# A change to a kernel

A Trainium2 kernel in Tile. Each change is traced through the code before it is run; then its result is given, and at the end why.

## The inputs

From the reference program:

~~~python
D_MODEL = 1024
BATCH = 1
SEQ = 1024
DEPTH = 2
GRID_W = 64
CTX_LEN = 256
MLA_HEADS = 8
QK_NOPE = 64
QK_ROPE = 32
V_HEAD = 64
Q_LORA = 384
KV_LORA = 256
AXIS_ROPE = QK_ROPE // 2
ROPE_BASE = 10000.0
Q_BLOCK = 128
FNET_GROUPS = 4
FNET_GROUP_W = 64
FNET_W = FNET_GROUPS * FNET_GROUP_W
HYENA_W = 256
HYENA_CONV = 3
FILTER_EMB = 33
FILTER_ORDER = 64
DECAY_TARGET = 1e-2
FAST_DECAY_PCT = 0.3
SLOW_DECAY_PCT = 1.5
MLA_W = MLA_HEADS * V_HEAD
MIX_W = MLA_W + FNET_W + HYENA_W
OFF_Q = 0
OFF_KV = OFF_Q + Q_LORA
OFF_KR = OFF_KV + KV_LORA
OFF_F = OFF_KR + QK_ROPE
OFF_H = OFF_F + FNET_W
IN_W = OFF_H + 3 * HYENA_W
D_FF = 4 * D_MODEL
N_MOD = 6
EPS = 1e-6
kernel_name = "hymba_mla_fnet_hyena_dit_trunk"
_drawn_inputs = setup_inputs
def setup_inputs(seed: int = 0) -> dict:
    key = jax.random.key(seed)
    ks = jax.random.split(key, 26)
    def nrm(k, shape, scale):
        return jax.random.normal(k, shape, jnp.float32) * scale
    D = D_MODEL
    return {
        "x": nrm(ks[0], (BATCH, SEQ, D), 1.0),
        "c": nrm(ks[1], (BATCH, D), 1.0),
        "ctx": nrm(ks[2], (BATCH, CTX_LEN, D), 1.0),
        "c_ctx": nrm(ks[3], (D,), 1.0),
        "norm1_g": 1.0 + nrm(ks[4], (DEPTH, D), 0.05),
        "norm2_g": 1.0 + nrm(ks[5], (DEPTH, D), 0.05),
        "w_mod": nrm(ks[6], (DEPTH, D, N_MOD * D), 0.5 * D ** -0.5),
        "b_mod": nrm(ks[7], (DEPTH, N_MOD * D), 0.01),
        "w_in": nrm(ks[8], (DEPTH, D, IN_W), D ** -0.5),
        "q_norm_g": 1.0 + nrm(ks[9], (DEPTH, Q_LORA), 0.05),
        "kv_norm_g": 1.0 + nrm(ks[10], (DEPTH, KV_LORA), 0.05),
        "w_uq": nrm(ks[11], (DEPTH, Q_LORA, MLA_HEADS * (QK_NOPE + QK_ROPE)), Q_LORA ** -0.5),
        "w_ukv": nrm(ks[12], (DEPTH, KV_LORA, MLA_HEADS * (QK_NOPE + V_HEAD)), KV_LORA ** -0.5),
        "hy_conv_w": nrm(ks[13], (DEPTH, HYENA_CONV, 3 * HYENA_W), HYENA_CONV ** -0.5),
        "hy_conv_b": nrm(ks[14], (DEPTH, 3 * HYENA_W), 0.01),
        "hy_w1": nrm(ks[15], (DEPTH, FILTER_EMB, FILTER_ORDER), FILTER_EMB ** -0.5),
        "hy_b1": nrm(ks[16], (DEPTH, FILTER_ORDER), 0.1),
        "hy_freq": 1.0 + nrm(ks[17], (DEPTH, FILTER_ORDER), 0.05),
        "hy_w2": nrm(ks[18], (DEPTH, FILTER_ORDER, FILTER_ORDER), FILTER_ORDER ** -0.5),
        "hy_b2": nrm(ks[19], (DEPTH, FILTER_ORDER), 0.1),
        "hy_w3": nrm(ks[20], (DEPTH, FILTER_ORDER, 2 * HYENA_W), FILTER_ORDER ** -0.5),
        "hy_d": nrm(ks[21], (DEPTH, HYENA_W), 0.5),
        "w_out": nrm(ks[22], (DEPTH, MIX_W, D), MIX_W ** -0.5),
        "w_mlp1": nrm(ks[23], (DEPTH, D, D_FF), D ** -0.5),
        "w_mlp2": nrm(ks[24], (DEPTH, D_FF, D), D_FF ** -0.5),
        "final_norm_g": 1.0 + nrm(ks[25], (D,), 0.05),
    }
def setup_inputs(seed=0):
    import zlib
    import numpy as np
    out = dict(_drawn_inputs(seed))
    spreads = {}
    factors = {'ctx': 8.0,
     'c_ctx': 3.272,
     'norm1_g': 4.162,
     'q_norm_g': 8.0,
     'kv_norm_g': 8.0,
     'hy_conv_b': 8.0,
     'hy_w1': 4.009,
     'hy_b1': 8.0,
     'hy_freq': 8.0,
     'hy_w2': 3.535,
     'hy_b2': 8.0,
     'hy_w3': 3.245,
     'norm2_g': 4.78}
    for name, (base, spread) in spreads.items():
        noise = np.random.default_rng([zlib.crc32(name.encode()), seed]).standard_normal(out[name].shape)
        drawn = base * np.exp(spread * noise) if base else spread * noise
        out[name] = __import__('jax').numpy.asarray(drawn.astype(out[name].dtype))
    for name, factor in factors.items():
        out[name] = (out[name] * factor).astype(out[name].dtype)
    return out
~~~

## The kernel

This version passes the check below. Parts that the changes do not touch are left out, as marked.

~~~python
import math
from contextlib import ExitStack
import numpy as np
import concourse.bacc as _bacc
import concourse.bass as bass
import concourse.tile as _tile
from concourse import mybir
from concourse.bass_utils import run_bass_kernel_spmd
F32 = mybir.dt.float32
F32R = mybir.dt.float32r
BF16 = mybir.dt.bfloat16
AF = mybir.ActivationFunctionType
ALU = mybir.AluOpType
AX = mybir.AxisListType
PSUM = bass.MemoryType.PSUM
DEPTH = 2
D = 1024
SEQ = 1024
CTX = 256
TT = SEQ + CTX
ND = D // 128
HEADS = 8
EPS = 1e-6
CHUNKS = [(0, 512), (512, 1024), (1024, 1280)]
WRAW = 1024
KPOS = 258
# ... lines 27 to 32 stand in the diff
SWAP8 = [i ^ 8 for i in range(32)]
C_N1, C_N2, C_NF = 0, 16, 32
C_QG, C_KVG = 40, 46
C_BM = 50
C_CW, C_CB = 146, 182
C_HD = 194
C_FB1, C_FRQ, C_FB2 = 198, 199, 200
NCOLS = 201
def trunk(tc, a):
    nc = tc.nc
    V, S, G, T = nc.vector, nc.scalar, nc.gpsimd, nc.tensor
    with ExitStack() as top:
        P0 = top.enter_context(tc.tile_pool(name="P0", bufs=1))
        cols = P0.tile([128, NCOLS], F32, name="cols")
        ident = P0.tile([128, 128], F32, name="ident")
        ones = P0.tile([128, 128], F32, name="ones")
        epsc = P0.tile([128, 1], F32, name="epsc")
        modc = P0.tile([128, DEPTH, 2, 48], F32, name="modc")
        gsc = P0.tile([128, DEPTH, 2, 2, ND], F32, name="gsc")
        inorm = P0.tile([128, DEPTH, 2, 2], F32, name="inorm")
        acol = P0.tile([128, 20], F32, name="acol")
        nc.sync.dma_start(out=cols, in_=a["cols"])
        V.memset(ones, 1.0)
        V.memset(epsc, EPS)
        d_z = tc.dram_tile([2, 128, TT], F32, name="d_z")
        d_x0 = tc.dram_tile([2, 128, TT], F32, name="d_x0")
        d_cat = [tc.dram_tile([128, TT], F32, name=f"d_cat{k}") for k in range(8)]
        d_qr = [tc.dram_tile([2, 128, TT], F32, name=f"d_qr{i}") for i in range(2)]
        d_qk = [[tc.dram_tile([2, 128, TT], F32, name=f"d_qk{w}{pr}") for pr in range(4)] for w in range(2)]
        d_h2 = tc.dram_tile([128, TT], F32, name="d_h2")
# ... lines 63 to 68 stand in the diff
        banks = ["ps", 8]
        now = {}
        def tick():
            for g in list(background):
                g[2] += g[1]
                while g[2] >= 1.0 and g in background:
                    g[2] -= 1.0
                    if next(g[0][0], g) is g:
                        g[0].pop(0)
                        if not g[0]:
                            background.remove(g)
        def spawn(rate, *gens):
            channel = [list(gens), rate, 0.0]
            if gens:
                background.append(channel)
            return channel
        def join(channel, gen):
            channel[0].append(gen)
            if channel not in background:
                background.append(channel)
        def drain(gen):
            for _ in gen:
                pass
        def finish():
            while background:
                tick()
        ring = {"at": 0, "slots": []}
        def slots(*more):
            ring["slots"] = [(P0, "wr", 3)] * 3 + [m for m in more for _ in range(m[2])]
        slots()
        def nt(name, dt=F32, n=512):
            return P0.tile([128, n], dt, tag="nt", bufs=4, name=name)
        def wload(src, n, rows=128, shape=None):
            ring["at"] = (ring["at"] + 1) % len(ring["slots"])
            pool, tag, bufs = ring["slots"][ring["at"]]
            t = pool.tile([128, WRAW], F32, tag=tag, bufs=bufs, name="wr")
            dst = t[:rows, :n] if shape is None else t[:rows, :n].rearrange("p (t c) -> p t c", t=shape)
            nc.sync.dma_start(out=dst, in_=src)
            return t
        def wsplit(t, n):
            hi = P0.tile([128, 1024], F32R, tag="wh", bufs=2, name="wh")
            lo = P0.tile([128, 1024], F32R, tag="wl", bufs=2, name="wl")
            S.copy(hi[:, :n], t[:, :n])
            G.tensor_tensor(lo[:, :n], t[:, :n], hi[:, :n].bitcast(F32), op=ALU.subtract)
            return hi, lo
        def mm3(ps, lh, ll, rh, rl, first, last):
            T.matmul(ps, lhsT=lh, rhs=rh, start=first, stop=False)
            T.matmul(ps, lhsT=lh, rhs=rl, start=False, stop=False)
            T.matmul(ps, lhsT=ll, rhs=rh, start=False, stop=last)
        def split_ps(hi, lo, ps):
            S.copy(hi, ps)
            V.tensor_tensor(lo, ps, hi.bitcast(F32), op=ALU.subtract)
        def split_sb(hi, lo, src, eng=None):
            S.copy(hi, src)
            (eng or V).tensor_tensor(lo, src, hi.bitcast(F32), op=ALU.subtract)
        def load_crow(crow):
            nc.sync.dma_start(out=crow, in_=a["cvecb"])
            S.activation(crow, crow, AF.Silu)
        def modulation(l, crow, which, streams, load=None):
            for s in which:
                for j in range(ND):
                    n = s * ND + j
                    w = (load or wload)(a["wmod"][l, n], 1024)
                    for st in streams(s):
                        jk = nt("junk", BF16, 1024)
                        V.scalar_tensor_tensor(jk, w, 1.0, crow[:, st, :], op0=ALU.mult, op1=ALU.mult,
                                               accum_out=modc[:, l, st, n : n + 1])
                    yield
                for st in streams(s):
                    m = modc[:, l, st, s * ND : (s + 1) * ND]
                    V.tensor_tensor(m, m, cols[:, C_BM + 48 * l + s * ND : C_BM + 48 * l + (s + 1) * ND], op=ALU.add)
                    if s in (1, 4):
                        i = 0 if s == 1 else 1
                        g0 = (C_N1 if s == 1 else C_N2) + l * ND
                        V.scalar_tensor_tensor(gsc[:, l, st, i, :], m, 1.0, cols[:, g0 : g0 + ND], op0=ALU.add, op1=ALU.mult)
        def first_modulation(psp):
            ps = [psp.tile([128, 512], F32, tag="ps", name="psm") for _ in range(2)]
            for k in range(ND):
# ... lines 147 to 150 left out
            pt = psp.tile([128, 512], F32, tag="ps", name="psm")
# ... lines 152 to 157 left out
            p4 = pt[:, :16].rearrange("p (j t) -> p j t", t=2)
# ... lines 159 to 163 left out
        def xcol(xT, m, c0, c1):
            return xT[m][0][:, c0:c1] if c0 < SEQ else xT[m][1][:, c0 - SEQ : c1 - SEQ]
        def square_into(acc, x, tmp, first, eng=None):
# ... lines 167 to 169 left out
        def sums_by(acc, xs):
            def after(mg):
                for m in (2 * mg, 2 * mg + 1):
                    square_into(acc, xs[m], nt("sq")[:, : acc.shape[1]], m == 0)
            return after
        def rstd_diag(acc, n, dim, dg):
            m = n // 128
            ps = now["ps"].tile([128, 512], F32, tag="ps", name="psn")
            for i in range(m):
                T.matmul(ps[:, 2 * i : 2 * i + 2], lhsT=acc[:, i * 128 : i * 128 + 128], rhs=ones[:, :2], start=True, stop=True)
            c = P0.tile([128, 4], F32, tag="rc", bufs=2, name="rc")
            S.activation(c[:, :m], ps[:, 0 : 2 * m : 2], AF.Sqrt, bias=epsc, scale=1.0 / dim)
            V.reciprocal(c[:, :m], c[:, :m])
            V.tensor_tensor(dg.rearrange("p (m t) -> p m t", t=128), ident.unsqueeze(1).to_broadcast([128, m, 128]),
                            c[:, :m].unsqueeze(2).to_broadcast([128, m, 128]), op=ALU.mult)
        def rstd_rows(dg, n, r=None):
            pr = now["ps"].tile([128, 512], F32, tag="ps", name="psn")
            T.matmul(pr[:, :n], lhsT=ones, rhs=dg, start=True, stop=True)
            r = r if r is not None else nt("rstd")
            S.copy(r[:, :n], pr[:, :n])
            return r
        def norm_apply(l, i, xs, hs, st, r, js, share=False):
            n = xs[0].shape[1]
            for j in js:
# ... lines 194 to 196 left out
                hi, lo = hs[j]
# ... lines 198 to 206 left out
        def norm_gen(l, i, xT, c0, c1, hs, acc, dg):
            n = c1 - c0
            xs = [xcol(xT, j, c0, c1) for j in range(ND)]
            yield
            rstd_diag(acc, n, D, dg)
            for _ in range(2 if i == 1 else 1):
                yield
            r = rstd_rows(dg, n)
            norm_apply(l, i, xs, hs, 0 if c0 < SEQ else 1, r, range(4))
            yield
            norm_apply(l, i, xs, hs, 0 if c0 < SEQ else 1, r, range(4, ND))
            yield
        def norm_late(l, xT, c0, c1, hs):
            acc = nt("acc")[:, : c1 - c0]
            after = sums_by(acc, [xcol(xT, j, c0, c1) for j in range(ND)])
# ... lines 222 to 225 left out
        def final_sums(acc, xs, ps):
            add = sums_by(acc, xs)
            def after(mg):
                if mg < 3:
                    return add(mg)
                sq = [nt("sq")[:, : acc.shape[1]] for _ in range(2)]
                for s, x in zip(sq, xs[6:]):
                    S.activation(s, x, AF.Square)
                for i, s in enumerate((acc, *sq)):
                    T.matmul(ps, lhsT=ones, rhs=s, start=i == 0, stop=i == 2)
            return after
        def final_gen(xT, pool, acc, c0, c1, ps=None):
            n = c1 - c0
            if ps is None:
                for _ in range(1):
                    yield
                dg = nt("dg")[:, :n]
# ... lines 243 to 255 left out
        def new_h(pool, chunks):
            return [(c0, c1, [tuple(pool.tile([128, c1 - c0], F32R, name=f"h{u}{c0}_{j}") for u in "hl") for j in range(ND)], [])
                    for c0, c1 in chunks]
# ... lines 259 to 264 left out
        def sine_layers(pool, psp):
# ... lines 266 to 271 left out
            h2 = pool.tile([128, TT], F32, name="h2")
            def sines(lhs, src, cb, dst, n):
                ps = psp.tile([128, 512], F32, tag="ps", name="psf")
# ... lines 275 to 289 left out
        def filters(l, pool, psp):
            rows = slice(64 * l, 64 * l + 64)
            h2 = pool.tile([128, TT], F32, name="h2")
# ... lines 293 to 295 left out
            def filter_tile(t0, dd, acc, first):
# ... lines 297 to 312 left out
                hi, lo = (pool.tile([128, 512], F32R, tag="heho", bufs=10 if l == 0 else 8, name="heho") for _ in range(2))
# ... lines 314 to 385 left out
                        ce = pool.tile([128, 2, 2, 256], F32, tag="ce", bufs=1, name="ce")
# ... lines 387 to 418 left out
        def hyena_apply(l, stream, pool, psp):
            L, t0 = (SEQ, 0) if stream == 0 else (CTX, SEQ)
            R = 4 if L == SEQ else 1
# ... lines 422 to 550 left out
                ps = psp.tile([128, 512], F32, tag="ps", name="psa")
# ... lines 552 to 557 left out
            zh, zl = (pool.tile([1, FCH], F32R, name=f"z{u}") for u in "hl")
# ... lines 559 to 576 left out
                ps = psp.tile([128, 512], F32, tag="ps", name="psa")
# ... lines 578 to 615 left out
                    ps = psp.tile([128, 512], F32, tag="ps", name="psa")
# ... lines 617 to 646 left out
        def in_proj(l, h, pool, psp, open_fn, open_pq, close_h, open_heads):
# ... lines 648 to 654 left out
            def proj(what, chs):
                ws = [wsplit(wload(src, 8 * ncol), 8 * ncol) for src, ncol, _ in what]
                for c0, c1 in chs:
                    hs, todo = by[c0]
                    for g in todo:
                        drain(g)
                    for (wh, wl), (_, ncol, evac) in zip(ws, what):
                        ps = psp.tile([128, 512], F32, tag="ps", name="psi")
# ... lines 663 to 713 left out
            wk = P0.tile([128, ND, 2, 32], F32R, tag="wh", bufs=2, name="wk")
# ... lines 715 to 718 left out
            for c0, c1 in call:
                hs, todo = by[c0]
                for g in todo:
                    drain(g)
                n = c1 - c0
                ps = psp.tile([128, 512], F32, tag="ps", name="psi")
# ... lines 725 to 787 left out
                ps = psp.tile([128, 2, 256], F32, tag="ps", name="psv")
# ... lines 789 to 797 left out
            psr = psp.tile([128, 512], F32, tag="ps", name="psr")
# ... lines 799 to 809 left out
                    ps = psp.tile([128, 512], F32, tag="ps", name="psi")
# ... lines 811 to 848 left out
        def new_head(l, h, pool):
            Tq = SEQ if l == DEPTH - 1 else TT
            qk = [pool.tile([128, 2, TT], F32R, tag=f"qk{w}", bufs=2, name="qk") for w in range(2)]
            for w, te in ((0, Tq), (1, TT)):
                src = d_kr[:, :, :te] if w else d_qr[h // 4][:, 32 * (h % 4) : 32 * (h % 4) + 32, :te]
                nc.sync.dma_start(out=qk[w][64:96, :, :te].bitcast(F32), in_=src.rearrange("u p c -> p u c"))
            return qk
        def load_head(l, h, pool, heads, qk):
            if qk is None:
                qk = new_head(l, h, pool)
                rows = slice(64 * (h % 2), 64 * (h % 2) + 64)
# ... lines 860 to 867 left out
        def attention(l, heads, room, hpool, pools, psp, first):
            last = l == DEPTH - 1
# ... lines 870 to 872 left out
            def scores(h, q2, i):
# ... lines 874 to 881 left out
                P = pool.tile([128, TT], F32, tag="p", bufs=4, name="p")
# ... lines 883 to 894 left out
                ac, nac = acol[:, qt : qt + 1], acol[:, 10 + qt : 11 + qt]
# ... lines 896 to 911 left out
            def ptile(nb):
# ... lines 913 to 919 left out
                for _ in range(2):
                    at = shared["t"] = (shared.get("t", -1) + 1) % 7
                    p = pools[-1] if at >= 3 else pool
                    pair.append(p.tile([128, nb, 256], F32R, tag="pt4", bufs=3 if p is pool else 7 - 3, name="pt"))
# ... lines 924 to 981 left out
            for n in range(0, len(units), 2):
                h, q2, _ = units[n]
# ... lines 984 to 995 left out
        def resid(l, s, m, c0, c1, ps, xT):
            st = 0 if c0 < SEQ else 1
            g = modc[:, l, st, s * ND + m : s * ND + m + 1]
            x = xcol(xT, m, c0, c1)
            V.scalar_tensor_tensor(x, ps[:, : c1 - c0], g, x, op0=ALU.mult, op1=ALU.add)
        def half_k(l, s, wsrc, rhs, chs, xT, psp, w0=None, after=None):
            for mg in range(4):
                wh, wl = w0 if mg == 0 and w0 is not None else wsplit(wload(wsrc[mg], 1024), 1024)
                for c0, c1, cc in chs:
                    for u in range(2):
                        ps = psp.tile([128, 512], F32, tag="ps", name="pso")
                        for k in range(4):
                            ks = slice((u * 4 + k) * 128, (u * 4 + k + 1) * 128)
                            rh, rl = (x[:, c0 - cc : c1 - cc] for x in rhs[k][cc])
                            mm3(ps[:, : c1 - c0], wh[:, ks], wl[:, ks], rh, rl, k == 0, k == 3)
                        resid(l, s, 2 * mg + u, c0, c1, ps, xT)
                    if after is not None:
                        after(mg)
                    tick()
        def new_cat(l, pool):
            cself = [c for c in CHUNKS if c[0] < SEQ or l < DEPTH - 1]
            return [{c0: [pool.tile([128, c1 - c0], F32R, name=f"cat{k}_{c0}{u}") for u in range(2)] for c0, c1 in cself}
                    for k in range(4)]
        def load_cat(l, cat, k0):
            for k in range(4):
                for s0, s1 in ((0, SEQ),) if l == DEPTH - 1 else ((0, SEQ), (SEQ, TT)):
                    w = wload(d_cat[k0 + k][:, s0:s1], s1 - s0)
                    for c0 in cat[k]:
                        if s0 <= c0 < s1:
                            split_sb(*cat[k][c0], w[:, c0 - s0 : min(c0 + 512, s1) - s0])
                yield
        def split_cat(cat, raw):
            for k in range(4):
                for c0, (hi, lo) in cat[k].items():
                    split_sb(hi, lo, raw[k][:, c0 : c0 + hi.shape[1]])
        def load_x(l, xT):
            for m in range(ND):
                if l == 0:
                    for u, (s0, s1) in enumerate(((0, SEQ), (SEQ, TT))):
# ... lines 1035 to 1067 stand in the diff
                     pools[0].tile([128, CTX], F32, name=f"xC{j}") if l < DEPTH else None) for j in range(ND)]
        def pool_(name, side="left", space=None, bufs=1):
            kw = dict(name=name, bufs=bufs, reuse_waits="tile")
            if space is not None:
                kw["space"] = space
            else:
                kw["side"] = side
            return tc.tile_pool(**kw)
        def side_job(l, psp, xctx, xs, rctx, raw):
# ... lines 1077 to 1083 stand in the diff
            for k in range(4):
                t = pool.tile([128, TT], F32, name=f"raw{k}")
                nc.sync.dma_start(out=t[:, :te], in_=d_cat[4 + k][:, :te])
                raw.append(t)
            raw.append(wsplit(wload(a["wout"][l, 1, 0], 1024), 1024))
            yield
        both = lambda s: (0, 1)
        xctx = [ExitStack(), ExitStack()]
        hctx = ExitStack()
        xT = alloc_x(xctx, 0)
        pctx = ExitStack()
        h = []
        for l in range(DEPTH):
            last = l == DEPTH - 1
            cself = [c for c in CHUNKS if c[0] < SEQ] if last else CHUNKS
            qctx = ExitStack()
            cctx = ExitStack()
            sctx = ExitStack()
            banks[:] = ["ps", 8]
            if l == 0:
                now["ps"] = pctx.enter_context(pool_("psA", space=PSUM, bufs=8))
            with pctx:
                psp = now["ps"]
                if l == 0:
                    h = new_h(hctx.enter_context(pool_("PH0")), CHUNKS)
                    PCS = sctx.enter_context(pool_("PCS"))
                    with pool_("PN", "right") as PN, pool_("PF") as PF:
                        sines = sine_layers(PF, psp)
                        next(sines)
                        csil = PN.tile([128, ND, 2], F32, name="csil")
# ... lines 1114 to 1116 left out
                        slots((PN, "wr2", 3), (P0, "wh", 2), (P0, "wl", 2))
                        load_x(0, xT)
                        spawn(0.4, sines)
                        rs = [PN.tile([128, c1 - c0], F32, name=f"r{c0}") for c0, c1 in CHUNKS]
                        def first_rstd(i):
                            c0, c1 = CHUNKS[i]
                            dg = nt("dg")[:, : c1 - c0]
                            rstd_diag(rs[i], c1 - c0, D, dg)
                            rstd_rows(dg, c1 - c0, rs[i])
                        crow = PCS.tile([128, 2, 1024], F32, name="crow")
                        for i, (r, (c0, c1, hs, _)) in enumerate(zip(rs, h)):
                            for j in range(ND):
                                square_into(r, xcol(xT, j, c0, c1), nt("sq")[:, : c1 - c0], j == 0, G)
                                tick()
                            if i == 0:
                                load_crow(crow)
                                spawn(0.4, first_modulation(psp))
                                spawn(0.4, modulation(0, crow, (0,), both))
# ... lines 1135 to 1139 left out
                        slots()
                        for r, (c0, c1, hs, _) in zip(rs, h):
                            norm_apply(0, 0, [xcol(xT, j, c0, c1) for j in range(ND)], hs, 0 if c0 < SEQ else 1, r, range(ND), True)
                    xctx[1].close()
                    xctx[0].close()
                else:
                    xctx[1].close()
                PT = qctx.enter_context(pool_(f"PT{l}", "right"))
                if l == 0:
                    PCW = sctx.enter_context(pool_("PCW"))
                    def mod_load(src, n):
                        t = PCW.tile([128, WRAW], F32, tag="wr2", bufs=2, name="wm")
                        nc.sync.dma_start(out=t, in_=src)
                        return t
                    spawn(1.15, modulation(0, crow, (2, 4, 3, 5), both, mod_load))
                def open_fn():
                    return cctx.enter_context(pool_(f"PFN{l}", "right"))
                def open_pq():
                    cctx.close()
                    sctx.close()
                    return qctx.enter_context(pool_(f"PQ{l}", "right"))
                heads, room, actx, hpool = {}, {}, ExitStack(), []
                def open_heads():
                    hpool.append(actx.enter_context(pool_(f"PQK{l}")))
                    room.update((h, new_head(l, h, hpool[0])) for h in range(2))
                    load_head(l, 0, hpool[0], heads, room[0])
                    return room
                last_pair = in_proj(l, h, PT, psp, open_fn, open_pq, hctx.close, open_heads)
# ... lines 1168 to 1174 stand in the diff
                def first():
                    yield from last_pair(psp)
# ... lines 1177 to 1183 stand in the diff
            psp = now["ps"] = pctx.enter_context(pool_(f"psC{l}", space=PSUM, bufs=8))
            PEc = ExitStack()
            with pool_(f"PD{l}") as pool:
                slots((pool, "wr2", 4))
                cat = new_cat(l, pool)
                split_cat(cat, raw)
                rctx.close()
                cat2 = new_cat(l, PEc.enter_context(pool_(f"PE{l}", "right")))
                spawn(0.7, load_cat(l, cat2, 0))
                half_k(l, 2, a["wout"][l, 1], cat, chs, xT, psp, raw[4])
# ... lines 1194 to 1226 stand in the diff
                        for c0, c1, cc in ((0, 512, 0), (512, 768, 512), (768, 1024, 512)):
                            acc = fp.tile([128, c1 - c0], F32, name=f"facc{c0}")
                            xs = [xcol(xT, j, c0, c1) for j in range(ND)]
                            ps = psp.tile([128, 512], F32, tag="ps", name="psn")[:, : c1 - c0] if c1 == SEQ else None
                            half_k(l, 5, a["w2"][l, 7], us, [(c0, c1, cc)], xT, psp,
                                   after=sums_by(acc, xs) if ps is None else final_sums(acc, xs, ps))
                            join(norms, final_gen(xT, fp, acc, c0, c1, ps))
                        finish()
                        return
                    h.extend(new_h(hctx.enter_context(pool_(f"PH{l+1}")), CHUNKS))
                    with pool_("PRM") as pool:
                        room = [pool.tile([128, 512], F32, name=f"nm{i}") for i in range(3)]
                        for i, (c0, c1, hs, todo) in enumerate(h):
                            if c0 >= SEQ:
                                half_k(l, 5, a["w2"][l, 7], us, [(c0, c1, c0)], xT, psp)
                                g = norm_late(l + 1, xT, c0, c1, hs)
                                todo.append(g)
                                join(norms, g)
                                continue
                            acc, dg = room[i], room[2]
                            half_k(l, 5, a["w2"][l, 7], us, [(c0, c1, c0)], xT, psp,
                                   after=sums_by(acc, [xcol(xT, j, c0, c1) for j in range(ND)]))
                            for j in range(ND):
                                nc.sync.dma_start(out=d_xs[j, :, c0:c1], in_=xcol(xT, j, c0, c1))
                            g = norm_gen(l + 1, 0, xT, c0, c1, hs, acc, dg)
                            todo.append(g)
                            join(norms, g)
# ... lines 1254 to 1260 stand in the diff
        pctx.close()
def _parts(t):
    t = np.ascontiguousarray(t, np.float32)
    def f32r(v):
        u = v.view(np.uint32).astype(np.uint64)
        return ((u + 2047 + ((u >> 12) & 1)) >> 12 << 12).astype(np.uint32).view(np.float32)
    hi = f32r(t)
    return np.ascontiguousarray(np.concatenate([hi, f32r(t - hi)], -1))
def _tables():
    f32 = np.float32
    t = {}
    j = np.arange(256)
    b = np.arange(256)
    ft = np.zeros((128, 4, 2, 2, 256))
    it = np.zeros((128, 4, 2, 2, 256))
    for r in range(4):
        ang = np.pi * (((2 * b[None, :] + 1) * (4 * j[:, None] + r)) % 4096) / 2048.0
        for cs, fn in enumerate((np.cos, np.sin)):
# ... lines 1279 to 1284 left out
    for g in range(4):
        w = 2 * np.pi * ((np.arange(64)[:, None] * np.arange(33)[None, :]) % 64) / 64.0
        for u, sign in enumerate((1.0, -1.0)):
# ... lines 1288 to 1319 left out
    lo = math.log(1e-2) / 1.5
    hi = math.log(1e-2) / 0.3
    deltas = np.abs(np.linspace(lo, hi, 256)).astype(f32)
    for L, zk, dk in ((1024, "zemb", "decay"), (256, "zembc", "decayc")):
# ... lines 1324 to 1328 left out
        R = 4 if L == 1024 else 1
# ... lines 1330 to 1335 left out
def pack(x, c, ctx, c_ctx, norm1_g, norm2_g, w_mod, b_mod, w_in, q_norm_g, kv_norm_g, w_uq, w_ukv, hy_conv_w, hy_conv_b,
# ... lines 1337 to 1370 left out
    ks = np.array([(g, k) for g in range(4) for k in range(1, 32)] + [(g, 0) for g in range(4)])
# ... lines 1372 to 1375 left out
    o["w1"] = A(np.stack([np.stack([ktiles(w_mlp1[l][:, 128 * i : 128 * i + 128]) for i in range(32)]) for l in range(DEPTH)])).reshape(DEPTH, 32, 128, 1024)
    w2 = w_mlp2.reshape(DEPTH, 8, 4, 128, 4, 2, 128)
# ... lines 1378 to 1384 left out
    cc = np.zeros((128, NCOLS), np.float32)
# ... lines 1386 to 1394 left out
    hs = [2, 4, 3, 5, 0, 1]
# ... lines 1396 to 1415 left out
~~~

## The check

Each version is built for the chip and then run in the instruction-level simulator with its race detector on. The run must end, and the outputs must be finite and agree with the reference within bounds. A version can fail by a data race, a semaphore race, a deadlock, NaN or inf, wrong values, a read of memory that it has not written, or a refusal by the build. The simulator fills memory that was never written with NaN and refuses most reads of bytes that still belong to an earlier tile. Tile gives a tile its slot at its first write; tiles of one tag take their slots in the order in which the code first writes them, while other ready work may be reordered; a deadlock over slots is found when the kernel is built. The race detector takes semaphore waits and drains, with what follows from them, as order. Queue order serves between TensorE's matmuls and transposes, except in the row-tile case below; on another engine it does not order a compute instruction's write after an earlier compute instruction's read, whatever the distance. It also counts as data races, when nothing orders them, two engines on one PSUM bank and 32-partition quadrant, reads included; two matmuls from different row tiles of one tiling mode into one bank and quadrant; and two Pool instructions in which different Q7 cores both read or both write the same 16 partitions, the cores being counted from each operand's start partition. A wait on an engine's compute instruction covers its earlier compute instructions. Most reads of SBUF or PSUM bytes last written under another tensor's name are refused, padding included.

## Change 1, to the kernel above

~~~diff
--- before.py
+++ after.py
@@ -27,6 +27,7 @@
 FCH = 260
 INV2PI = float(np.float32(1.0 / (2.0 * math.pi)))
 MAGIC = 12582912.0
+AHEAD = 4
 PI_C1 = 6.28125
 PI_C2 = float(np.float32(2.0 * math.pi - PI_C1))
 PI_F = 3.14159250259
@@ -63,6 +64,9 @@
         d_kr = tc.dram_tile([2, 32, TT], F32, name="d_kr")
         d_xs = tc.dram_tile([8, 128, SEQ], F32, name="d_xs")
         d_v = tc.dram_tile([10, 128, 512], F32, name="d_v")
+        d_x2 = [tc.dram_tile([128, TT], F32, name=f"d_x2{m}") for m in range(ND)]
+        d_u = [tc.dram_tile([128, TT], F32, name=f"d_u{m}") for m in range(32)]
+        d_s1 = [tc.dram_tile([128, 512], F32, name=f"d_s1{m}") for m in range(AHEAD)]
         d_kh = {(l, s): tc.dram_tile([2, 128, 2048 if s == 0 else 512], F32, name=f"d_kh{l}{s}")
                 for l, s in ((0, 0), (0, 1), (1, 0))}
         background = []
@@ -1035,33 +1039,153 @@
                         nc.sync.dma_start(out=xT[m][u], in_=a["xin"][:, m, s0:s1])
                 else:
                     nc.sync.dma_start(out=xT[m][0], in_=d_xs[m])
-        def mlp(l, xT, h, pool, psp, last_passes):
-            chunks = [(c0, c1, c0) for c0, c1, _, _ in h]
+        def norm_blocks(l, xs0, xs1, ops, acc, dg, sh4):
+            shift = lambda j: modc[:, l, 0, 3 * ND + j : 3 * ND + j + 1]
+            gain = lambda j: gsc[:, l, 0, 1, j : j + 1]
+            def scaled(j, x, r):
+                V.scalar_tensor_tensor(x, x, gain(j), r, op0=ALU.mult, op1=ALU.mult)
+            def parts(name, k, j, x):
+                hi, lo = ops[name][k]
+                S.activation(hi, x, AF.Identity, bias=shift(j))
+                V.scalar_tensor_tensor(lo, x, shift(j), hi.bitcast(F32), op0=ALU.add, op1=ALU.subtract)
+            def rows(acc):
+                rstd_diag(acc, 512, D, dg)
+                for _ in range(2):
+                    yield
+                return rstd_rows(dg, 512)
+            def first(acc):
+                yield
+                r = yield from rows(acc)
+                for j in range(ND):
+                    scaled(j, xs0[j], r)
+                    parts("b11" if j < 4 else "b21", j % 4, j, xs0[j])
+                    if j % 2:
+                        yield
+            def second(acc):
+                yield
+                r = yield from rows(acc)
+                V.tensor_tensor(sh4, modc[:, l, 0, 3 * ND + 4 : 3 * ND + 8], modc[:, l, 0, 3 * ND : 3 * ND + 4], op=ALU.subtract)
+                for k in range(4):
+                    scaled(4 + k, xs1[4 + k], r)
+                    parts("b22", k, 4 + k, xs1[4 + k])
+                    if k % 2:
+                        yield
+                for k in range(4):
+                    scaled(k, xs1[k], r)
+                    t = nt("t1")
+                    V.tensor_tensor(t, xs1[k], xs0[k], op=ALU.subtract)
+                    split_sb(*ops["t1"][k], t, G)
+                    yield
+                    t3 = nt("t3")
+                    V.scalar_tensor_tensor(t3, xs1[4 + k], sh4[:, k : k + 1], xs1[k], op0=ALU.add, op1=ALU.subtract)
+                    split_sb(*ops["t3"][k], t3, G)
+                    t2 = nt("t2")
+                    V.scalar_tensor_tensor(t2, xs1[4 + k], shift(4 + k), t, op0=ALU.add, op1=ALU.subtract)
+                    split_sb(*ops["t2"][k], t2, G)
+                    yield
+                    t4 = nt("t4")
+                    V.scalar_tensor_tensor(t4, xs0[4 + k], shift(4 + k), t2, op0=ALU.add, op1=ALU.subtract)
+                    split_sb(*ops["t4"][k], t4, V)
+                    yield
+            return first(acc[0]), second(acc[1])
+        def up(l, ops, hx, opening, psp, chain):
+            def prod(w, at, name):
+                ps = psp.tile([128, 512], F32, tag="ps", name="psm")
+                for k in range(4):
+                    ks = slice(at + k * 128, at + k * 128 + 128)
+                    mm3(ps, w[0][:, ks], w[1][:, ks], *ops[name][k], k == 0, k == 3)
+                return ps
+            pool = None
+            def room(name):
+                return nt(name) if pool is None else pool.tile([128, 512], F32, tag="c", bufs=6, name=name)
+            def out(c, m, t0):
+                n = c.shape[1]
+                S.activation(c, c, AF.Square)
+                nc.sync.dma_start(out=d_u[m][:, t0 : t0 + n], in_=c)
+            def block(m, t0, x, y):
+                c = room("c")
+                V.tensor_tensor(c, x, y, op=ALU.add)
+                S.activation(c, c, AF.Relu)
+                out(c, m, t0)
+            def context(w, m):
+                if hx is None:
+                    return
+                ps = psp.tile([128, 512], F32, tag="ps", name="psm")[:, :CTX]
+                for k in range(ND):
+                    mm3(ps, w[0][:, k * 128 : k * 128 + 128], w[1][:, k * 128 : k * 128 + 128], *hx[k], k == 0, k == ND - 1)
+                c = room("c")[:, :CTX]
+                S.activation(c, ps, AF.Relu)
+                out(c, m, SEQ)
+            def top(j, raw):
+                w = wsplit(raw, 1024)
+                p1 = prod(w, 0, "b11")
+                p2 = prod(w, 512, "b21")
+                s1 = room("s1")
+                S.copy(s1, p1)
+                block(2 * j, 0, s1, p2)
+                context(w, 2 * j)
+                return s1
+            for j in range(AHEAD):
+                nc.sync.dma_start(out=d_s1[j], in_=top(j, wload(a["w1"][l, 2 * j], 1024)))
+                for _ in range(4):
+                    tick()
+            for g in chain:
+                drain(g)
+            pool = opening()
+            slots((pool, "wr2", 2))
+            for j in range(16):
+                A1, A2 = (wload(a["w1"][l, 2 * j + u], 1024) for u in range(2))
+                a11, a12, a21, a22 = A1[:, :512], A1[:, 512:], A2[:, :512], A2[:, 512:]
+                if j < AHEAD:
+                    s1 = room("s1")
+                    nc.sync.dma_start(out=s1, in_=d_s1[j])
+                else:
+                    s1 = top(j, A1)
+                r41, r32 = (pool.tile([128, 1024], F32, tag="ws", bufs=2, name="ws") for _ in range(2))
+                G.tensor_tensor(r41[:, 512:], a21, a22, op=ALU.add)
+                V.tensor_tensor(r32[:, 512:], r41[:, 512:], a11, op=ALU.subtract)
+                V.tensor_tensor(r41[:, :512], a12, r32[:, 512:], op=ALU.subtract)
+                V.tensor_tensor(r32[:, :512], a11, a21, op=ALU.subtract)
+                w = wsplit(r41, 1024)
+                p3 = prod(w, 0, "b22")
+                p5 = prod(w, 512, "t1")
+                tick()
+                w = wsplit(r32, 1024)
+                p7 = prod(w, 0, "t3")
+                p6 = prod(w, 512, "t2")
+                V.tensor_tensor(s1, s1, p6, op=ALU.add)
+                u3 = room("u3")
+                V.tensor_tensor(u3, s1, p7, op=ALU.add)
+                V.tensor_tensor(s1, s1, p5, op=ALU.add)
+                block(2 * j + 1, 512, u3, p5)
+                block(2 * j, 512, s1, p3)
+                tick()
+                w = wsplit(A2, 1024)
+                p4 = prod(w, 512, "t4")
+                block(2 * j + 1, 0, u3, p4)
+                context(w, 2 * j + 1)
+                tick()
+        def down(l, xT, chunks, pools, psp, last_passes):
+            def load(hc):
+                us = []
+                for j in range(4):
+                    u = {c0: tuple(pools[hc % 2].tile([128, c1 - c0], F32R, tag=f"u{c1 - c0}", bufs=16 if c1 - c0 == 512 else 8,
+                                             name=f"u{x}") for x in "hl") for c0, c1, _ in chunks}
+                    for s0, s1 in ((0, SEQ), (SEQ, TT)):
+                        here = sorted(c0 for c0 in u if s0 <= c0 < s1)
+                        if here:
+                            w = wload(d_u[hc * 4 + j][:, s0:s1], s1 - s0)
+                            for c0 in here:
+                                hi, lo = u[c0]
+                                split_sb(hi, lo, w[:, c0 - s0 : c0 - s0 + hi.shape[1]], G if c0 == 0 else V)
+                    us.append(u)
+                return us
+            us = load(0)
             for hc in range(8):
-                us = [{} for _ in range(4)]
-                for js in ((0, 1), (2, 3)) if hc == 0 else ((j,) for j in range(4)):
-                    ws = {j: wsplit(wload(a["w1"][l, hc * 4 + j], 1024), 1024) for j in js}
-                    todo = [(j, c) for c in h[:-1] for j in js] + [(j, h[-1]) for j in js]
-                    for j, (c0, c1, hs, gens) in todo:
-                        for g in gens:
-                            drain(g)
-                        wh, wl = ws[j]
-                        n = c1 - c0
-                        ps = psp.tile([128, 512], F32, tag="ps", name="psm")
-                        for k in range(ND):
-                            mm3(ps[:, :n], wh[:, k * 128 : k * 128 + 128], wl[:, k * 128 : k * 128 + 128], hs[k][0], hs[k][1],
-                                k == 0, k == ND - 1)
-                        r = nt("rl")
-                        S.activation(r[:, :n], ps[:, :n], AF.Relu)
-                        V.scalar_tensor_tensor(r[:, :n], ps[:, :n], 0.0, r[:, :n], op0=ALU.max, op1=ALU.mult)
-                        uh = pool.tile([128, n], F32R, tag=f"u{n}", bufs=16 if n == 512 else 8, name="uh")
-                        ul = pool.tile([128, n], F32R, tag=f"u{n}", bufs=16 if n == 512 else 8, name="ul")
-                        split_sb(uh, ul, r[:, :n])
-                        us[j][c0] = (uh, ul)
-                        tick()
+                now_, us = us, load(hc + 1) if hc < 7 else None
                 if hc < 7:
-                    half_k(l, 5, a["w2"][l, hc], us, chunks, xT, psp)
-            last_passes(us)
+                    half_k(l, 5, a["w2"][l, hc], now_, chunks, xT, psp)
+            last_passes(now_)
         def alloc_x(ctx, l):
             pools = [c.enter_context(pool_(f"P{u}{l}", "right")) for c, u in zip(ctx, ("XC", "X"))]
             return [(pools[1].tile([128, SEQ], F32, name=f"xT{j}"),
@@ -1077,7 +1201,9 @@
             with pool_(f"PHY{l}", "right") as pool:
                 for stream in range(1 if l == DEPTH - 1 else 2):
                     yield from hyena_apply(l, stream, pool, psp)
-            xs[:] = alloc_x(xctx, l + 1)
+            pools = [c.enter_context(pool_(f"P{u}F{l}", "right")) for c, u in zip(xctx, ("X", "XC"))]
+            xs[:] = [(pools[0].tile([128, SEQ], F32, name=f"xT{j}"),
+                      pools[1].tile([128, CTX], F32, name=f"xC{j}") if l < DEPTH - 1 else None) for j in range(ND)]
             load_x(l, xs)
             te = SEQ if l == DEPTH - 1 else TT
             pool = rctx.enter_context(pool_(f"PR{l}", "right"))
@@ -1168,7 +1294,7 @@
                 slots()
             banks[:] = ["pa", 3]
             octx, xctx = xctx, [ExitStack(), ExitStack()]
-            rctx = ExitStack()
+            rctx, fctx = ExitStack(), [ExitStack(), ExitStack()]
             xT, raw = [], []
             with pool_(f"psB{l}", space=PSUM) as psp, pool_(f"PAT{l}") as pool, ExitStack() as more:
                 pools = [pool]
@@ -1177,7 +1303,7 @@
                     qctx.close()
                     octx[0].close()
                     pools.append(more.enter_context(pool_(f"PAU{l}")))
-                    spawn(0.72 if last else 0.88, side_job(l, psp, xctx, xT, rctx, raw))
+                    spawn(0.72 if last else 0.88, side_job(l, psp, fctx, xT, rctx, raw))
                 attention(l, heads, room, hpool[0], pools, psp, first())
             actx.close()
             chs = [(c0, c1, c0) for c0, c1 in cself]
@@ -1194,33 +1320,58 @@
                 finish()
                 slots()
             PMc = ExitStack()
+            PB = PMc.enter_context(pool_(f"PB{l}"))
+            operand = lambda p, name: [tuple(p.tile([128, 512], F32R, name=f"{name}{u}{k}") for u in "hl") for k in range(4)]
+            ops = {name: operand(PB, name) for name in ("b11", "b21")}
             PM = PMc.enter_context(pool_(f"PM{l}"))
-            h2 = new_h(PM, cself if last else cself[2:] + cself[:2])
-            crow = PM.tile([128, 2, 1024], F32, name="crow")
-            norms = spawn(1)
-            halves = [(c0, c1, cc, hs, todo) for cc, ce, hs, todo in h2
-                      for c0, c1 in (((cc, cc + 256), (cc + 256, ce)) if last and cc else ((cc, ce),))]
-            for i, (c0, c1, cc, hs, todo) in enumerate(halves):
-                acc, dg = (crow[:, i % 2, u * 512 : u * 512 + c1 - c0] for u in range(2))
-                part = [tuple(x[:, c0 - cc : c1 - cc] for x in p) for p in hs]
-                half_k(l, 2, a["wout"][l, 0], cat2, [(c0, c1, cc)], xT, psp,
-                       after=sums_by(acc, [xcol(xT, j, c0, c1) for j in range(ND)]))
-                g = norm_gen(l, 1, xT, c0, c1, part, acc, dg)
-                todo.append(g)
+            hx = None if last else new_h(PM, CHUNKS[2:])[0][2]
+            acc = [PM.tile([128, 512], F32, name=f"nacc{i}") for i in range(2)]
+            dg = PM.tile([128, 512], F32, name="ndg")
+            sh4 = PM.tile([128, 4], F32, name="sh4")
+            norms = norm_blocks(l, [x[0][:, :512] for x in xT], [x[0][:, 512:] for x in xT], ops, acc, dg, sh4)
+            todo = ([] if last else [(CHUNKS[2], acc[1], norm_gen(l, 1, xT, SEQ, TT, hx, acc[1][:, :CTX], dg[:, :CTX]))]) + \
+                [(CHUNKS[i], acc[i], norms[i]) for i in range(2)]
+            for (c0, c1), ac, g in todo:
+                add = sums_by(ac[:, : c1 - c0], [xcol(xT, j, c0, c1) for j in range(ND)])
+                def after(mg, c0=c0, c1=c1, add=add):
+                    add(mg)
+                    for j in (2 * mg, 2 * mg + 1):
+                        nc.sync.dma_start(out=d_x2[j][:, c0:c1], in_=xcol(xT, j, c0, c1))
+                half_k(l, 2, a["wout"][l, 0], cat2, [(c0, c1, c0)], xT, psp, after=after)
                 spawn(1, g)
             PEc.close()
+            fctx[1].close()
+            PT = PMc.enter_context(pool_(f"PT{l}"))
+            ops.update({name: operand(PT, name) for name in ("b22", "t1", "t3", "t2", "t4")})
+            wctx = ExitStack()
+            def opening():
+                fctx[0].close()
+                return wctx.enter_context(pool_(f"PA{l}", "right"))
+            up(l, ops, hx, opening, psp, [g for _, _, g in todo])
+            slots()
+            wctx.close()
+            PMc.close()
+            xT = alloc_x(xctx, l + 1 if not last else DEPTH)
+            uctx = ExitStack()
             with pool_(f"PU{l}", "right") as pool:
+                pools = [uctx.enter_context(pool_(f"PV{l}")), pool]
+                for m in range(ND):
+                    for x, (s0, s1) in zip(xT[m], ((0, SEQ), (SEQ, TT))):
+                        if x is not None:
+                            nc.sync.dma_start(out=x, in_=d_x2[m][:, s0:s1])
                 if not last:
+                    crow = pools[0].tile([128, 2, 1024], F32, name="crow")
                     def late_modulation():
                         for _ in range(3):
                             yield
                         load_crow(crow)
                         yield from modulation(1, crow, (1, 0, 2, 4, 3, 5), lambda s: (0, 1) if s < 2 else (0,))
-                    spawn(0.45, late_modulation())
+                    spawn(2.0, late_modulation())
                 h = []
                 def last_passes(us):
                     finish()
-                    PMc.close()
+                    slots()
+                    uctx.close()
                     norms = spawn(1)
                     if last:
                         fp = hctx.enter_context(pool_("PFO"))
@@ -1254,7 +1405,8 @@
                         for _, _, _, todo in h[:-1]:
                             for g in todo:
                                 drain(g)
-                mlp(l, xT, h2, pool, psp, last_passes)
+                slots((pools[0], "wr2", 3))
+                down(l, xT, chs, pools, psp, last_passes)
         hctx.close()
         xctx[1].close()
         xctx[0].close()
~~~

### Trace

1. Hunks in the diff's order.
- `AHEAD = 4`, with new DRAM tiles `d_x2`, `d_u` and `d_s1`.
- `mlp` is replaced by `norm_blocks`, `up` and `down`. These use PSUM tag "ps" and P0 tag "nt" (4 bufs). They add pool tags "c" (6), "ws" (2), "wr2" (2) and `u512`/`u256`.
- `side_job` opens the X pool first and XC second, into `fctx`.
- `xctx` and `fctx` are separated at the attention stage.
- The second-norm section now has pools PB, PM, PT and PA. The half_k calls spill x to `d_x2`, then `up` runs, and x is reloaded into `alloc_x` for `down`.
- The late modulation rate becomes 2.0, and its `crow` sits in PV.

2. Is the algebra right? Let A = W with a11, a12, a21, a22, and let B be the normalised x.
- `r41[:, 512:]` = a21+a22 = S1. `r32[:, 512:]` = S1-a11 = S2. `r41[:, :512]` = a12-S2 = S4. `r32[:, :512]` = a11-a21 = S3.
- T1 = B12-B11, where the shifts cancel. T2 = B22-T1. T3 = B22-B12 uses `sh4`, the difference of the shifts. T4 = B21-T2.
- Products: p3 = S4·B22, p5 = S1·T1, p7 = S3·T3, p6 = S2·T2, p4 = a22·T4.
- Results: C12 = P1+P6+P5+P3, C22 = P1+P6+P7+P5, C21 = P1+P6+P7+P4, C11 = P1+P2.
- These are the seven-product identities with T4 taken as B21-T2, so `block(2 * j + 1, 0, u3, p4)` has the right sign. The algebra holds.

3. Are the operands legal? Each `V.tensor_tensor` that takes PSUM pairs one PSUM input with SBUF: `s1, p6`, `s1, p7`, `u3, p5` and `s1, p3`. The Trainium skill's PSUM page allows one PSUM tensor input to a VectorE instruction, and no line here has two. The G operations, namely the sum of a21 and a22 and the lo parts, use SBUF only. No fault here.

4. Does space hold during `up` with PT open and X not yet closed, at l=0?
- P0: small tiles about 3104 B, wr 12288, wh 8192, wl 8192, nt 8192, in all 39968.
- PB: 2·4·2·2048 = 32768.
- PM: hx 16384, acc and dg 6144, sh4 32, in all 22560.
- PT: 5·4·2·2048 = 81920.
- X: 32768.
- The total is 209984. The SBUF page gives about 208 KiB usable, which is 212992, so it fits by about 3000 B on the printed tiles. PA later needs 8192+12288+8192 = 28672 in place of X's 32768.

5. Pool nesting. `fctx` holds X first and XC second, both on the right. PR is closed before PE opens, then PEc, `fctx[1]` and, inside `opening`, `fctx[0]` are closed. That is last in, first out. At that point every norm generator has been drained, and `xs0`/`xs1` are not read afterwards. The context x sits in XC, which `fctx[1].close()` releases. Its generator has had two half_k calls, eight ticks, and `norm_gen` with i=1 ends on its sixth `next`. Its reads are already issued.

6. Who writes `ops["b11"]` and `ops["b21"]` before the first read? The only writer is `parts("b11" if j < 4 else "b21", ...)` inside `first`. The first reader is `p1 = prod(w, 0, "b11")` in `top`, called from the AHEAD loop in `up`. Ticks have to be counted, since `first` advances only through `tick` or `drain`.

7. At l=0 the `todo` order is context, block 0, block 1.
- `half_k` on (0,512): 4 ticks, then `spawn(1, first)`.
- `half_k` on (512,1024): one tick for each of mg = 0..3, so 4 ticks in all. At rate 1 each tick gives exactly one `next`, because `g[2]` goes from 0 to 1 and back to 0.
- `next` 1 stops at the opening `yield`. `next` 2 runs `rstd_diag` and stops at the first yield of `range(2)`. `next` 3 stops at the second. `next` 4 gets `r` from `rstd_rows`, handles j=0 and j=1, and stops at `if j % 2: yield`.

After the fourth tick only b11[0] and b11[1] have writers. b11[2] and b11[3] come at `next` 5, and b21[0..3] at `next` 6 and 7.

8. Does anything between there and `top(0)` advance the generator? The lines are `spawn(1, g)`, `PEc.close()`, `fctx[1].close()`, opening PT, `ops.update(...)` and `up(...)`. `up` defines closures and goes straight to `top(j, wload(a["w1"][l, 2 * j], 1024))`. `wload`, `wsplit`, `prod` and `mm3` contain no tick. The four ticks stand after `top(0)` returns, and `for g in chain: drain(g)` stands after the whole AHEAD loop. The removed code had `for g in gens: drain(g)` before each product, and that drain has gone.

9. So in code order, trip 0 issues matmuls with k=2 reading `ops["b11"][2]`, then k=3, and then p2 over all of b21. Not one of these tiles has been written by any instruction. Tile tracks a read against earlier writes in the trace, and none exist, so no dependency makes the matmul follow the later `parts`. The later write is treated as a write after a read. A tile has no slot before its first write either. The bytes read are unwritten, or hold what an earlier pool left there.

10. Does l=1 differ? There `todo` is block 0 then block 1, and the count of 4 is the same. At j=1 the four ticks after `top(0)` have completed `first`, so trips 1 to 3 and everything after the drain read written tiles. Only trip 0 is at fault, on every schedule and in both layers.

11. Slots of "nt". During the AHEAD loop `second` can hold `r` and `t` (or `t2`), while `top` holds `s1` and one `c`. That makes four live tiles. `first` reads its `r` for the last time on the third tick, and `second` takes its own on the fourth, so a fifth is never live. No deadlock is apparent.

12. `down`: u tiles alternate between PV and PU. hc=7 uses `pools[1]`, so `uctx.close()` before `last_passes` uses them frees only PV. `d_u[m]` is fully written (columns 0:512, 512:1024, and the context when l=0), and `te` past SEQ is not loaded at l=1. For j < AHEAD, `s1` comes back from `d_s1[j]`, which the top loop wrote. At l=1 the reload skips the `None` context tiles.

13. Weighing: algebra, space and slots close. The one certain fault is the read of b11[2], b11[3] and b21 before any writer, met at the first `top` of layer 0. It is likely to show as a read of unwritten or foreign memory. NaN further on, or a complaint from the build about a tile without a slot, are the lesser possibilities.

Verdict before the run: it reads memory that it has not written, or goes out of bounds (chance of passing: 4 in 100).

### Result

The version read memory that it had not written, or went out of bounds.

~~~text
RuntimeError: Attempt to read data for sbuf tensor b21h0_8363 (id: 1190) accessed memory that's potentially conflicting with
  - cat1_5121_7890 (line 1021, 
~~~

## Trying a fix

Step 9 found it: `b21h0` is the hi tile of `b21[0]`, read by p2 in `top(0)` before any `parts`, while its bytes still carry `cat1_512`'s hi/lo tile 1 (line 1021, message cut there). The generators ahead of `second` must finish before the first `top`.

~~~diff
--- before.py
+++ after.py
@@ -1126,4 +1126,6 @@
                 context(w, 2 * j)
                 return s1
+            for g in chain[:-1]:
+                drain(g)
             for j in range(AHEAD):
                 nc.sync.dma_start(out=d_s1[j], in_=top(j, wload(a["w1"][l, 2 * j], 1024)))
~~~

Draining `chain[:-1]` puts every write of b11, b21 and `hx` before p1 in code order; `second` still advances on the ticks of the AHEAD loop. An exhausted generator is simply popped by `tick`. In "nt", `r`, `t`, `s1` and `c` make four, as before, and no pool grows. What remains is a fault in `down` or in the accuracy of the seven products that this read hid. Chance of passing: 77 in 100.

The patched version passed the check.

The pass bears out that the missing order was the fault and that no second one hid behind it for this check; the patched version was not run on a chip. The patch cures the fault. It moves three remaining steps of `first` ahead of `top(0)`; the AHEAD loop stays beside `second`. A drain just before `up(...)` would serve too. "before any `parts`" holds for `b21` only: `b11[0]` and `b11[1]` were written.

## Why change 1 failed

The rule comes from the check: most reads of SBUF or PSUM bytes last written under another tensor's name are refused, and this matmul's read is one of them. Tile orders a read only after writes that stand earlier in the code. The old `mlp` met this with `for g in gens: drain(g)` before each product. By the code a chip would multiply stale bytes and give wrong numbers, since nothing orders the later write before the read; not run.

The trace in hindsight. The verdict before the run was right. Steps 6 to 9 decided it: four ticks give four `next` calls, and the drain stands after the loop.

Step 12 is right that nothing past SEQ is loaded at l=1 but names the wrong thing: `down` has no `te`; an empty `here` list skips the context columns. Step 3 gives its list of PSUM pairs as complete, but it leaves out `s1, p2`, `s1, p5` and `u3, p4`; each of these also has one PSUM input, so its conclusion stands.

The message settles that `b21` was read before its write; that this was at the first `top`, and that `b11[2]` was unwritten too, follows from the tick count and is not shown by it. Tile may reorder ready work, so the matmuls of `p2` can pass those of `p1` that wait for `b11[1]`; that is likely why `b21` is named first. The message does not say whether the `cat1_5121` tile is PD's or PE's; PD's is likely, since PB opens on the side that PD has freed.

The algebra of step 2 and the slots of step 11 were tested by the patched version's pass, which met no deadlock and kept the values within bounds. That version drains `first` before the loop, so it did not test the part of step 11 on the `r` of `first` during the loop.

To carry over. When a change starts consuming tiles that a background generator fills, count its `next` calls up to the first read; where they do not cover every write that is read there, the generator must be advanced past those writes before that read, by a drain, `finish()` or more ticks, not after the loop.
